# A change to a kernel

A Trainium2 kernel in Tile. Each change is traced through the code before it is run; then its result is given, and at the end why.

## The inputs

From the reference program:

~~~python
D_MODEL = 1024
BATCH = 1
SEQ = 256
DEPTH = 2
N_A_LAYERS = DEPTH // 2
N_B_LAYERS = DEPTH - N_A_LAYERS
D_FF = ((8 * D_MODEL // 3 + 255) // 256) * 256
N_FFN_PER_LAYER = 2
POOL_WINDOWS = (2, 4, 8, 16)
POOL_GROUPS = len(POOL_WINDOWS)
POOL_GROUP_DIM = D_MODEL // POOL_GROUPS
ATTN_GROUPS = ((128, 1), (512, 4), (2048, 16))
N_ATTN_GROUPS = len(ATTN_GROUPS)
HEAD_DIM = 64
HEADS_PER_GROUP = D_MODEL // (2 * HEAD_DIM)
QKV_WIDTH = N_ATTN_GROUPS * HEADS_PER_GROUP * HEAD_DIM
O_WIDTH = HEADS_PER_GROUP * HEAD_DIM
ROPE_THETA = 10000.0
N_NORMS_PER_LAYER = 6
RMS_EPS = 1e-6
NEG_BIG = -1e30
kernel_name = "yoco_pool_dilated_attn_macaron"
_drawn_inputs = setup_inputs
def setup_inputs(seed: int = 0) -> dict:
    key = jax.random.key(seed)
    ks = jax.random.split(key, 16)
    f32 = jnp.float32
    def w(k, shape, fan_in):
        return jax.random.normal(k, shape, f32) * (fan_in ** -0.5)
    x = jax.random.normal(ks[0], (BATCH, SEQ, D_MODEL), f32)
    offset = jax.random.randint(ks[1], (BATCH, 1), 0, 1024, dtype=jnp.int32)
    positions = (jnp.arange(SEQ, dtype=jnp.int32)[None, :] + offset).astype(jnp.int32)
    norm_gain = 1.0 + 0.05 * jax.random.normal(ks[2], (DEPTH, N_NORMS_PER_LAYER, D_MODEL), f32)
    ffn_w_gate = w(ks[3], (DEPTH, N_FFN_PER_LAYER, D_MODEL, D_FF), D_MODEL)
    ffn_w_up = w(ks[4], (DEPTH, N_FFN_PER_LAYER, D_MODEL, D_FF), D_MODEL)
    ffn_w_down = w(ks[5], (DEPTH, N_FFN_PER_LAYER, D_FF, D_MODEL), D_FF)
    pool_w_in = w(ks[6], (N_A_LAYERS, D_MODEL, D_MODEL), D_MODEL)
    pool_w_group = w(ks[7], (N_A_LAYERS, POOL_GROUPS, POOL_GROUP_DIM, POOL_GROUP_DIM), POOL_GROUP_DIM)
    pool_scale = 1.0 + 0.1 * jax.random.normal(ks[8], (N_A_LAYERS, D_MODEL), f32)
    pool_w_out = w(ks[9], (N_A_LAYERS, D_MODEL, D_MODEL), D_MODEL)
    kv_norm_gain = 1.0 + 0.05 * jax.random.normal(ks[10], (D_MODEL,), f32)
    w_k = w(ks[11], (D_MODEL, QKV_WIDTH), D_MODEL)
    w_v = w(ks[12], (D_MODEL, QKV_WIDTH), D_MODEL)
    attn_w_q = w(ks[13], (N_B_LAYERS, D_MODEL, QKV_WIDTH), D_MODEL)
    attn_w_o = w(ks[14], (N_B_LAYERS, O_WIDTH, D_MODEL), O_WIDTH)
    return {
        "x": x, "positions": positions, "norm_gain": norm_gain,
        "ffn_w_gate": ffn_w_gate, "ffn_w_up": ffn_w_up, "ffn_w_down": ffn_w_down,
        "pool_w_in": pool_w_in, "pool_w_group": pool_w_group, "pool_scale": pool_scale,
        "pool_w_out": pool_w_out, "kv_norm_gain": kv_norm_gain, "w_k": w_k, "w_v": w_v,
        "attn_w_q": attn_w_q, "attn_w_o": attn_w_o,
    }
def setup_inputs(seed=0):
    import zlib
    import numpy as np
    out = dict(_drawn_inputs(seed))
    spreads = {}
    factors = {}
    for name, (base, spread) in spreads.items():
        noise = np.random.default_rng([zlib.crc32(name.encode()), seed]).standard_normal(out[name].shape)
        drawn = base * np.exp(spread * noise) if base else spread * noise
        out[name] = __import__('jax').numpy.asarray(drawn.astype(out[name].dtype))
    for name, factor in factors.items():
        out[name] = (out[name] * factor).astype(out[name].dtype)
    return out
~~~

## The kernel

This version passes the check below. Parts that the changes do not touch are left out, as marked.

~~~python
import math
from contextlib import ExitStack, nullcontext
import numpy as np
import concourse.bass as bass
import concourse.tile as tile
from concourse import mybir
from concourse._compat import with_exitstack
from concourse.masks import make_identity
F32 = mybir.dt.float32
F32R = mybir.dt.float32r
BF16 = mybir.dt.bfloat16
I32 = mybir.dt.int32
AF = mybir.ActivationFunctionType
ALU = mybir.AluOpType
PSUM = bass.MemoryType.PSUM
P = 128
S = 256
D = 1024
FF = 2816
NF = FF // P
KC = D // P
POOL_WINDOWS = (2, 4, 8, 16)
NG = 5
TAIL = 6
DMA_SUMS = (2, 3)
WARM = 64
EPS = 1e-6
MAGIC = 12582912.0
SIN_MAX = 3.1415925
def two_pi_parts():
    parts, rest = [], 2.0 * math.pi
    for _ in range(4):
        e = math.floor(math.log2(abs(rest)))
        q = 2.0 ** (e - 7)
        c = math.floor(rest / q) * q
        parts.append(c)
        rest -= c
    return parts
@with_exitstack
def trunk_kernel(ctx: ExitStack, tc: tile.TileContext, x, pos, gains, pscale, ws, wq, invf, amask, pmat, icnt, out):
    nc = tc.nc
    cp = ctx.enter_context(tc.tile_pool(name="cp", bufs=1))
    rawp = ctx.enter_context(tc.tile_pool(name="rawp", bufs=3))
    xyp = ctx.enter_context(tc.tile_pool(name="xyp", bufs=2))
    hlp = ctx.enter_context(tc.tile_pool(name="hlp", bufs=6))
    atp = ctx.enter_context(tc.tile_pool(name="atp", bufs=2))
    s8p = ctx.enter_context(tc.tile_pool(name="s8p", bufs=5))
    s4p = ctx.enter_context(tc.tile_pool(name="s4p", bufs=1))
    gp = ctx.enter_context(tc.tile_pool(name="gp", bufs=1))
    sc4 = ctx.enter_context(tc.tile_pool(name="sc4", bufs=2))
    sc2 = ctx.enter_context(tc.tile_pool(name="sc2", bufs=7))
    sc1 = ctx.enter_context(tc.tile_pool(name="sc1", bufs=1))
    st = ctx.enter_context(tc.tile_pool(name="st", bufs=4))
    accp = ctx.enter_context(tc.tile_pool(name="accp", bufs=4, space=PSUM))
    gup = ctx.enter_context(tc.tile_pool(name="gup", bufs=2, space=PSUM))
    tpp = ctx.enter_context(tc.tile_pool(name="tpp", bufs=2, space=PSUM))
    h = [cp.tile([P, D], F32, name=f"h{i}") for i in range(2)]
    for k in range(2):
        nc.sync.dma_start(h[0][:, k * 512 : (k + 1) * 512], x[0:P, k * 512 : (k + 1) * 512])
    first_units = []
    ident = cp.tile([P, P], F32, name="ident")
    make_identity(nc, ident)
    nhalf = cp.tile([P, 1], F32, name="nhalf")
    nc.gpsimd.memset(nhalf, -0.5)
    zeros = cp.tile([P, P], BF16, name="zeros")
    nc.vector.memset(zeros, 0.0)
    warm = gup.tile([P, 512], F32, tag="gu", name="warm")
    for _ in range(WARM):
        nc.tensor.matmul(warm[:, 0:P], zeros, zeros, start=True, stop=True)
    block_no = [0]
    last = {}
    def load_raw(pool=rawp, tag="raw", raw=None, at=None):
        b = block_no[0]
        raw = pool.tile([P, 2, 1024], F32, tag=tag, name=f"{tag}{b}") if raw is None else raw
        for k in range(2) if at is None else (at,):
            last["dma"] = nc.sync.dma_start(raw[:, k], ws[b, :, k * 1024 : (k + 1) * 1024])
        block_no[0] += at != 0
        return raw
    def parts(raw, k, n=1024, xy=False):
        pool, tag = (xyp, "xy") if xy else (hlp, "hl")
        hl = pool.tile([P, 2, 1024], F32R, tag=tag, name="hl")
        nc.scalar.copy(hl[:, 0, :n], raw[:, k, :n])
        last["dve"] = nc.vector.tensor_sub(hl[:, 1, :n], raw[:, k, :n], hl[:, 0, :n])
        return hl[:, 0], hl[:, 1]
    def form(raw):
        hi, lo = [hlp.tile([P, 2, 1024], F32R, tag="hl", name=f"hl_{z}") for z in ("hi", "lo")]
        nc.scalar.copy(hi, raw)
        last["dve"] = nc.vector.tensor_sub(lo, raw, hi)
        return [(hi[:, k], lo[:, k]) for k in range(2)]
    def load_units(n, xy=False):
        units = []
        for b in range(n // 2):
            raw = load_raw()
            units += [parts(raw, k, xy=xy and b == 0) for k in range(2)]
        return units
    def load_form():
        return form(load_raw())
    def load_q_raw(pr, b):
        raw = rawp.tile([P, 2, 1024], F32, tag="raw", name=f"rawq{pr}{b}")
        nc.sync.dma_start(raw[:, :, :768], wq[pr * 2 + b])
        return raw
    def mm(o, l, r, start, stop):
        nc.tensor.matmul(o, l, r, start=start, stop=stop)
    def proj_mm(o, aT, i, units, n, nk=8, only=None):
        per = nk // len(units)
        for q, u in enumerate(units):
            if only is not None and q != only:
                continue
            for k in range(per):
                kc = q * per + k
                lo, hi = k * n, (k + 1) * n
                t = slice(i * P, (i + 1) * P)
                mm(o, aT[:, 0, kc, t], u[0][:, lo:hi], kc == 0, False)
                mm(o, aT[:, 0, kc, t], u[1][:, lo:hi], False, False)
                mm(o, aT[:, 1, kc, t], u[0][:, lo:hi], False, kc == nk - 1)
    def row_mm(f, l_hi, l_lo, u, first, last):
        mm(f[0], l_hi, u[0][:, 0:512], first, False)
        mm(f[1], l_hi, u[0][:, 512:1024], first, False)
        mm(f[0], l_hi, u[1][:, 0:512], False, False)
        mm(f[1], l_hi, u[1][:, 512:1024], False, False)
        mm(f[0], l_lo, u[0][:, 0:512], False, last)
        mm(f[1], l_lo, u[0][:, 512:1024], False, last)
    def half_mm(f, k, l_hi, l_lo, u, first, last):
        n = slice(k * 512, (k + 1) * 512)
        mm(f[k], l_hi, u[0][:, n], first, False)
        mm(f[k], l_hi, u[1][:, n], False, False)
        mm(f[k], l_lo, u[0][:, n], False, last)
    def in_turn(key):
        return tc.issue_after(last[key].ins) if key in last else nullcontext()
    def load_gain(idx, tag):
        g = gp.tile([P, D], F32, tag=tag, name=f"gain_{tag}_{idx}")
        for k in range(2):
            c = slice(k * 512, (k + 1) * 512)
            with in_turn("dma"):
                nc.sync.dma_start(g[:, c], gains[idx : idx + 1, c].to_broadcast([P, 512]))
        return g
    def rstd_of(halves, name):
        ss = st.tile([P, 2], F32, tag="ss", name=f"ss_{name}")
        for k in range(2):
            jk = sc1.tile([P, 512], BF16, tag="junk", bufs=1, name=f"jk_{name}{k}")
            nc.scalar.activation(jk, halves[k], AF.Square, scale=1.0 / 32.0, accum_out=ss[:, k : k + 1])
        ms = st.tile([P, 1], F32, tag="ms", name=f"ms_{name}")
        nc.vector.scalar_tensor_tensor(ms, ss[:, 0:1], EPS, ss[:, 1:2], op0=ALU.add, op1=ALU.add)
        rs = st.tile([P, 1], F32, tag="rs", name=f"rs_{name}")
        nc.gpsimd.tensor_tensor(rs, ms, nhalf, op=ALU.pow)
        return rs
    def post(i, f, gain, half, name, done=None):
        rs = rstd_of(f, f"p{name}{i}")
        y = sc4.tile([P, D], F32, tag="y", name=f"y_{name}{i}")
        for k in range(2):
            c = slice(k * 512, (k + 1) * 512)
            if half:
                nc.vector.scalar_tensor_tensor(y[:, c], f[k], 0.5, gain[:, c], op0=ALU.mult, op1=ALU.mult)
            else:
                nc.vector.tensor_mul(y[:, c], f[k], gain[:, c])
        for k in range(2):
            c = slice(k * 512, (k + 1) * 512)
            nc.vector.scalar_tensor_tensor(h[i][:, c], y[:, c], rs, h[i][:, c], op0=ALU.mult, op1=ALU.add)
            if done is not None:
                done(i, c)
    def transposed(i, src, dst, name, sums=None):
        for b in range(2):
            tp = tpp.tile([P, 4, P], F32, tag="tp", name=f"tp_{name}{i}{b}")
            for c in range(4):
                k = b * 4 + c
                nc.tensor.transpose(tp[:, c], src[:, k * P : (k + 1) * P], ident)
            d = dst[:, :, b * 4 : b * 4 + 4, i * P : (i + 1) * P]
            nc.scalar.copy(d[:, 0], tp)
            nc.vector.tensor_sub(d[:, 1], tp, d[:, 0])
            if sums is not None:
                sums.tp[i, b] = tp
    class Sums:
        def __init__(self, name):
            self.name = name
            self.out = atp.tile([P, 4, 2, 4, P], F32R, tag="aT", name=f"S_{name}")
            self.a, self.tp = {}, {}
        def tmp(self, k):
            return sc2.tile([P, 4, P], F32, tag="w2", name=f"sum_{self.name}{k}")
        def add(self, i):
            for b in range(2):
                self.add_half(i, b, self.tp.pop((i, b)))
        def add_half(self, i, b, tp):
            a = self.a
            if (i, b) != (1, 1):
# ... lines 185 to 190 left out
            if (i, b) == (1, 1):
                nc.vector.tensor_sub(a[1, 0], tp, a[1, 0])
                self.parts(0, a[1, 0])
                nc.vector.scalar_tensor_tensor(a[0, 0], a[0, 0], -1.0, a[1, 0], op0=ALU.mult, op1=ALU.subtract)
                self.parts(1, a[0, 0])
                nc.vector.scalar_tensor_tensor(a[0, 1], a[0, 1], -1.0, a[0, 0], op0=ALU.mult, op1=ALU.subtract)
                self.parts(3, a[0, 1])
        def parts(self, k, src):
            nc.scalar.copy(self.out[:, k, 0], src)
            nc.vector.tensor_sub(self.out[:, k, 1], src, self.out[:, k, 0])
    def row_rstd(i, name):
        return rstd_of([h[i][:, 0:512], h[i][:, 512:1024]], f"q{name}{i}")
    def norm(i, gain, name, rs=None, split=True):
        rs = row_rstd(i, name) if rs is None else rs
        y = sc4.tile([P, D], F32, tag="y", name=f"n_{name}{i}")
        for k in range(2):
            c = slice(k * 512, (k + 1) * 512)
            nc.vector.tensor_mul(y[:, c], h[i][:, c], gain[:, c])
        nc.vector.tensor_scalar_mul(y[:, 0:512], y[:, 0:512], rs)
        if split:
            nc.scalar.mul(y[:, 512:1024], y[:, 512:1024], rs)
        else:
            nc.vector.tensor_scalar_mul(y[:, 512:1024], y[:, 512:1024], rs)
        return y
    def pre(i, gain, aT, name):
        transposed(i, norm(i, gain, name), aT, name)
    def new_aT(name):
        return atp.tile([P, 2, KC, S], F32R, tag="aT", name=f"aT_{name}")
    def acc_pair(name):
        return [accp.tile([P, 512], F32, tag="acc", name=f"acc_{name}{k}") for k in range(2)]
    def ffn(n, aT, sums, boundary, middle=None, late=None):
        h2 = [s8p.tile([P, 2, 4, S], F32R, tag="s8", name=f"h2_{n}_{c}") for c in range(NG)]
        h2.append(s4p.tile([P, 2, 2, S], F32R, tag="s4", name=f"h2_{n}_{NG}"))
        act, prod = {}, {}
        def temp(name):
            return sc2.tile([P, 512], F32, tag="w2", name=f"{name}_{n}")
        def gate(c, i, g):
            w = g.shape[-1]
            act[c, i] = temp(f"s{c}{i}")
            nc.scalar.activation(act[c, i][:, :w], g, AF.Silu)
        def up(c, i, u):
            w = u.shape[-1]
            prod[c, i] = temp(f"m{c}{i}")
            nc.vector.tensor_mul(prod[c, i][:, :w], u, act[c, i][:, :w])
        def turn(c, i, nt=4):
            tp = tpp.tile([P, 4, P], F32, tag="tp", name=f"htp_{n}_{c}{i}")
            for k in range(nt):
                nc.tensor.transpose(tp[:, k], prod[c, i][:, k * P : (k + 1) * P], ident)
            d = h2[c][:, :, :nt, i * P : (i + 1) * P]
            nc.scalar.copy(d[:, 0], tp[:, :nt])
            nc.vector.tensor_sub(d[:, 1], tp[:, :nt], d[:, 0])
        def both(ps, units, qs=range(4)):
            for q in qs:
                for i in range(2):
                    proj_mm(ps[i], aT, i, units, 512, only=q)
        def bank():
            return accp.tile([P, 512], F32, tag="acc", name=f"st{n}")
        def product(ps, a, units, start):
            for k in range(4):
                u = [z[:, (k % 2) * 512 : (k % 2) * 512 + 512] for z in units[k // 2]]
# ... lines 251 to 259 left out
        def plain(i, j):
            return lambda z, k: aT[:, z, j * 4 + k, i * P : (i + 1) * P]
        def summed(s):
            return lambda z, k: sums.out[:, s, z, k]
        def add(dst, src, k):
            if k in DMA_SUMS:
                nc.gpsimd.dma_start(dst, src, accum_op=ALU.add)
            else:
                nc.vector.tensor_add(dst, dst, src)
        def pair(c, turns):
            g = [gup.tile([P, 512], F32, tag="gu", name=f"g_{n}_{c}{i}") for i in range(2)]
            us = load_form()
            both(g, us + us, (0,))
            turns[0]()
            both(g, us + us, (1,))
            x, y = [load_raw(xyp, "xy") for _ in range(2)]
            px = bank()
            product(px, plain(0, 0), form(x), True)
            p1 = temp("p1")
            nc.scalar.copy(p1, px)
            turns[1]()
            z = load_raw()
            add(x, y, 0)
            py = bank()
            product(py, summed(0), form(x), True)
            p5 = temp("p5")
            nc.scalar.copy(p5, py)
            us = load_form()
            both(g, us + us, (2, 3))
            for i in range(2):
                gate(c + 1, i, g[i])
            add(x, z, 1)
            product(px, summed(1), form(x), False)
            u1 = temp("u1")
            nc.scalar.copy(u1, px)
            product(py, summed(3), form(z), False)
            c01 = temp("c01")
            nc.vector.scalar_tensor_tensor(c01, py, -1.0, u1, op0=ALU.mult, op1=ALU.subtract)
            add(y, z, 2)
            g = [gup.tile([P, 512], F32, tag="gu", name=f"u_{n}_{c}{i}") for i in range(2)]
            us = load_form()
            both(g, us + us, (0, 1))
            product(px, summed(2), form(y), False)
            c11 = temp("c11")
            nc.vector.scalar_tensor_tensor(c11, px, -1.0, p5, op0=ALU.mult, op1=ALU.subtract)
            w = load_raw()
            pz = bank()
            product(pz, plain(0, 1), form(w), True)
            nc.vector.tensor_add(p1, pz, p1)
            gate(c, 0, p1)
            up(c, 0, c01)
            add(x, w, 3)
            product(px, plain(1, 1), form(x), False)
            gate(c, 1, px)
            up(c, 1, c11)
            us = load_form()
            both(g, us + us, (2,))
            turn(c, 0)
            both(g, us + us, (3,))
            for i in range(2):
                up(c + 1, i, g[i])
        units = first_units + (load_units(4) if first_units else load_units(8, True))
        first_units[:] = []
        gu = [acc_pair(f"b{n}{i}") for i in range(2)]
        if n == 0:
            for z in range(2):
                both([gu[0][z], gu[1][z]], units[z * 4 : z * 4 + 4])
        for i in range(2):
            if n > 0:
                proj_mm(gu[i][0], aT, i, units[:4], 512)
                proj_mm(gu[i][1], aT, i, units[4:], 512)
            gate(0, i, gu[i][0])
            up(0, i, gu[i][1])
        pair(1, [lambda: turn(0, 0), lambda: turn(0, 1)])
        if middle is not None:
            middle()
        def turns12():
            turn(1, 1)
            turn(2, 0)
        pair(3, [turns12, lambda: turn(2, 1)])
        units = load_units(4)
        ps = [gup.tile([P, 512], F32, tag="gu", name=f"g_{n}_{NG}{i}") for i in range(2)]
# ... lines 342 to 355 left out
        def down(c, i, u):
            d = h2[c // 4][:, :, c % 4, i * P : (i + 1) * P]
            row_mm(f[i], d[:, 0], d[:, 1], u, c == 0, c == NF - 1)
# ... lines 359 to 366 left out
        for i in range(2):
            if i == 0 or n == 3:
                for k in range(2):
                    for t in range(TAIL):
                        c = NF - TAIL + t
                        d = h2[c // 4][:, :, c % 4, i * P : (i + 1) * P]
                        half_mm(f[i], k, d[:, 0], d[:, 1], tail[t], c == 0, c == NF - 1)
            else:
                for t in range(TAIL):
                    down(NF - TAIL + t, i, tail[t])
            boundary(i, f[i])
    class Bound:
        def __init__(self, n, post_idx, half, pre_idx, sums=False):
            self.n, self.half, self.idx = n, half, (post_idx, pre_idx)
            self.want, self.sums = sums, None
        def prepare(self):
            self.gpost = load_gain(self.idx[0], "post")
            self.gpre = load_gain(self.idx[1], "pre")
            self.aT = new_aT(self.n)
            self.sums = Sums(self.n) if self.want else None
        def first(self, i, f):
            post(i, f, self.gpost, self.half, self.n)
        def second(self, i):
            self.y = norm(i, self.gpre, self.n)
        def third(self, i):
            transposed(i, self.y, self.aT, self.n, self.sums)
            if self.sums is not None:
                self.sums.add(i)
        def __call__(self, i, f):
            self.first(i, f)
            self.second(i)
            self.third(i)
    gpre = load_gain(0, "pre")
    aT = new_aT("x")
    sums = Sums("x")
    with tc.manual_schedule(engines={mybir.EngineType.DVE, mybir.EngineType.Activation}):
        y = norm(0, gpre, "x")
        raws = [load_raw(at=0)]
        first_units += [parts(raws[0], 0, xy=True)]
        nc.sync.dma_start(h[1], x[P:, :])
        transposed(0, y, aT, "x", sums)
        rs = row_rstd(1, "x")
        load_raw(at=1, raw=raws[0])
        first_units += [parts(raws[0], 1, xy=True)]
        y = norm(1, gpre, "x", rs, False)
        raws.append(load_raw())
        first_units += [parts(raws[1], 0)]
        transposed(1, y, aT, "x", sums)
        first_units += [parts(raws[1], 1)]
    for i in range(2):
        sums.add(i)
    pi32 = cp.tile([P, 2], I32, name="pi32")
    ivf = cp.tile([P, 32], F32, name="ivf")
    posf = cp.tile([P, 2], F32, name="posf")
    ang = cp.tile([P, 2, 32], F32, name="ang")
    nt = cp.tile([P, 2, 32], F32, name="nt")
    ctab = cp.tile([P, 2, 2, 32], F32, name="ctab")
    stab = cp.tile([P, 2, 2, 32], F32, name="stab")
    wr = cp.tile([P, 2, 32], F32, name="wr")
    def rope_tables():
        with in_turn("dma"), in_turn("dve"):
# ... lines 428 to 441 left out
            nc.vector.tensor_scalar(ang, ang, SIN_MAX, -SIN_MAX, op0=ALU.min, op1=ALU.max)
            nc.scalar.activation(ctab[:, :, 0], nt, AF.Sin)
            nc.scalar.activation(stab[:, :, 1], ang, AF.Sin)
            nc.vector.tensor_copy(ctab[:, :, 1], ctab[:, :, 0])
            nc.vector.tensor_scalar_mul(stab[:, :, 0], stab[:, :, 1], -1.0)
    go = Bound("f00", 1, True, 2)
    ffn(0, aT, sums, go, rope_tables)
    aT = go.aT
    go = Bound("m0", 3, False, 4, True)
    go.prepare()
    psc = cp.tile([P, KC], F32, name="psc")
    with in_turn("dma"):
        nc.sync.dma_start(psc, pscale.rearrange("(k p) -> p k", p=P))
    ic = s4p.tile([P, 4, S], F32, tag="s4", name="ic")
    with in_turn("dma"):
        nc.sync.dma_start(ic, icnt.to_broadcast([P, 4, S]))
    pm = s8p.tile([P, 2, 4, S], F32R, tag="s8", name="pm")
    raw = rawp.tile([P, 2, 1024], F32, tag="raw", name="rawpm")
    for si in range(2):
        nc.sync.dma_start(raw[:, si], pmat[si])
    nc.vector.tensor_copy(pm, raw.rearrange("p u (g t) -> p u g t", g=4))
    u_hl = [s8p.tile([P, 2, D], F32R, tag="s8", name=f"u{i}") for i in range(2)]
    units = load_units(8, True)
    uu = [acc_pair(f"u{i}") for i in range(2)]
    def u_proj(i, n):
        proj_mm(uu[i][n], aT, i, units[n * 4 : n * 4 + 4], 512)
        d = u_hl[i][:, :, n * 512 : (n + 1) * 512]
        nc.scalar.copy(d[:, 0], uu[i][n])
        nc.vector.tensor_sub(d[:, 1], uu[i][n], d[:, 0])
    yT = [s8p.tile([P, 2, 4, S], F32R, tag="s8", name=f"yT{k}") for k in range(2)]
    wg = []
    ph = [None] * 4
    def pooled(g):
        pp = gup.tile([P, 2, S], F32, tag="gu", name=f"pp{g}")
        for c in range(2):
            w = slice(g * 256 + c * P, g * 256 + (c + 1) * P)
            mm(pp[:, c], u_hl[0][:, 0, w], pm[:, 0, g], True, False)
            mm(pp[:, c], u_hl[0][:, 1, w], pm[:, 0, g], False, False)
            mm(pp[:, c], u_hl[1][:, 0, w], pm[:, 1, g], False, False)
            mm(pp[:, c], u_hl[1][:, 1, w], pm[:, 1, g], False, True)
        pf = sc2.tile([P, 2, S], F32, tag="w2", name=f"pf{g}")
        nc.vector.tensor_mul(pf, pp, ic[:, g : g + 1, :].to_broadcast([P, 2, S]))
        ph[g] = sc4.tile([P, 2, 2, S], F32R, tag="y", name=f"ph{g}")
        nc.scalar.copy(ph[g][:, 0], pf)
        nc.vector.tensor_sub(ph[g][:, 1], pf, ph[g][:, 0])
    def grouped(g):
        yp = gup.tile([P, 2, S], F32, tag="gu", name=f"yp{g}")
# ... lines 489 to 496 left out
        for m in range(2):
            k = g * 2 + m
            d = yT[k // 4][:, :, k % 4, :]
            nc.scalar.mul(d[:, 0], yp[:, m], psc[:, k : k + 1])
            nc.vector.scalar_tensor_tensor(
                d[:, 1], yp[:, m], psc[:, k : k + 1], d[:, 0].bitcast(F32), op0=ALU.mult, op1=ALU.subtract
            )
    u_proj(0, 0)
    u_proj(0, 1)
    u_proj(1, 0)
    wg += load_units(2)
    pooled(0)
    pooled(1)
    u_proj(1, 1)
    grouped(0)
    grouped(1)
# ... lines 513 to 517 left out
    units = load_units(8, True)
    def wout(k, i):
        d = yT[k // 4][:, :, k % 4, i * P : (i + 1) * P]
        row_mm(f[i], d[:, 0], d[:, 1], units[k], k == 0, k == 7)
# ... lines 522 to 524 left out
    for i in range(2):
        if i == 0:
            for n in range(2):
                for k in range(8 - TAIL, 8):
                    d = yT[k // 4][:, :, k % 4, i * P : (i + 1) * P]
                    half_mm(f[i], n, d[:, 0], d[:, 1], units[k], k == 0, k == 7)
        else:
            for k in range(8 - TAIL, 8):
                wout(k, i)
        go(i, f[i])
    prev, go = go, Bound("f01", 5, True, 6, True)
    ffn(1, prev.aT, prev.sums, go)
    hk = []
    def kv_input():
        kvgain = load_gain(12, "post")
        hk.append(new_aT("hk"))
        for i in range(2):
            with in_turn("dve"):
                y = norm(i, kvgain, "kv")
            transposed(i, y, hk[0], "kv")
    prev, go = go, Bound("f10", 7, True, 8)
    ffn(2, prev.aT, prev.sums, go, None, kv_input)
    hkT = hk[0]
    aT = go.aT
    go = Bound("m1", 9, False, 10, True)
    go.prepare()
    def rope(src, i, nh, name):
        r = sc2.tile([P, nh, 2, 32], F32, tag="w2", name=f"ra_{name}")
        b = sc2.tile([P, nh, 2, 32], F32, tag="w2", name=f"rb_{name}")
        s4 = src.rearrange("p (h two d) -> p h two d", two=2, d=32)
        c4 = ctab[:, i : i + 1].to_broadcast([P, nh, 2, 32])
        nc.vector.tensor_mul(r, s4, c4)
        for z in range(2):
            sz = stab[:, i, z : z + 1].to_broadcast([P, nh, 32])
            nc.vector.tensor_mul(b[:, :, z], s4[:, :, 1 - z], sz)
        nc.vector.tensor_add(r, r, b)
        return r.rearrange("p h two d -> p (h two d)")
    kv0 = s8p.tile([P, 2, 4, S], F32, tag="s8", name="kv0")
    kv1 = s8p.tile([P, 2, 4, S], F32, tag="s8", name="kv1")
    kv2 = s8p.tile([P, 2, 4, S], F32, tag="s8", name="kv2")
    kT = [kv0[:, 0], kv0[:, 1], kv1[:, 0]]
    vt = [t.rearrange("p c s -> p (c s)").rearrange("p (i n) -> p i n", i=2) for t in (kv1[:, 1], kv2[:, 0], kv2[:, 1])]
    for g in range(3):
        units = load_units(4, g % 2 == 0)
        for i in range(2):
            ps = gup.tile([P, 512], F32, tag="gu", name=f"kp{g}{i}")
            proj_mm(ps, hkT, i, units, 512)
            r = rope(ps, i, 8, f"k{g}{i}")
            tp = tpp.tile([P, 4, P], F32, tag="tp", name=f"ktp{g}{i}")
            for c in range(4):
                nc.tensor.transpose(tp[:, c], r[:, c * P : (c + 1) * P], ident)
            nc.scalar.copy(kT[g][:, :, i * P : (i + 1) * P], tp)
    for g in range(3):
        units = load_units(4, g % 2 == 1)
        for i in range(2):
            ps = gup.tile([P, 512], F32, tag="gu", name=f"vp{g}{i}")
            proj_mm(ps, hkT, i, units, 512)
            nc.scalar.copy(vt[g][:, i], ps)
    qx = [s8p.tile([P, 2, 1024], F32, tag="s8", name=f"qT{k}") for k in range(2)]
    qx.append(s4p.tile([P, 2, 512], F32, tag="s4", name="qT2"))
    qT = [qx[g // 2][:, g % 2].rearrange("p (r s) -> p r s", r=4) for g in range(3)]
    q01 = qx[0].rearrange("p g (r s) -> p g r s", r=4)
    am = qx[2][:, 0].bitcast(BF16).rearrange("p (i k) -> p i k", i=2)
    pTt = [t.rearrange("p (c t) -> p c t", c=4) for t in (qx[1][:, 1, 0:512], qx[1][:, 1, 512:1024])]
    nc.gpsimd.dma_start(am, amask.rearrange("i p k -> p i k"))
    sc, probs, pT, vo = {}, {}, {}, {}
    oT, acc_f = [None, None], [None, None]
    qp, qr = {}, {}
    def score_mm(pr, i, pool=accp, tag="acc"):
        q = [t[:, pr] for t in qT]
        t = slice(i * P, (i + 1) * P)
        b = [pool.tile([P, 512], F32, tag=tag, name=f"sc{i}_{pr}{e}") for e in range(2)]
# ... lines 597 to 602 left out
    def masked(pr, i, e):
        p = sc2.tile([P, 512], F32, tag="w2", name=f"p{i}_{pr}{e}")
        nm = st.tile([P, 1], F32, tag="nm", name=f"nm{i}_{pr}{e}")
        nc.vector.tensor_tensor_reduce(
            p, sc[pr, i][e], am[:, i], -0.125, 3.0e38, op0=ALU.add, op1=ALU.min, accum_out=nm
        )
        probs[pr, i, e] = p, nm
    def exped(pr, i, e):
        p, nm = probs[pr, i, e]
        den = st.tile([P, 1], F32, tag="den", name=f"den{i}_{pr}{e}")
        nc.scalar.activation(p, p, AF.Exp, bias=nm, scale=-1.0, accum_out=den)
        probs[pr, i, e] = p, den
    def over_sum(pr, i, e):
        p, den = probs[pr, i, e]
        rd = st.tile([P, 1], F32, tag="rd", name=f"rd{i}_{pr}{e}")
        nc.vector.reciprocal(rd, den)
        nc.vector.tensor_scalar_mul(p, p, rd)
    def p_turn(pr, i):
        for e in range(2):
            tp = tpp.tile([P, 4, P], F32, tag="tp", name=f"ptp{i}_{pr}{e}")
            for c in range(4):
                nc.tensor.transpose(tp[:, c], probs[pr, i, e][0][:, c * P : (c + 1) * P], ident)
            pT[pr, i, e] = tp
    def p_copy(pr, i, e):
        nc.scalar.copy(pTt[e], pT[pr, i, e])
    def value_mm(pr, i):
        if oT[i] is None:
            oT[i] = sc4.tile([P, 2, 4, P], F32R, tag="y", name=f"oT{i}")
        ob = gup.tile([P, 512], F32, tag="gu", name=f"ob{i}_{pr}")
        for c, (g, j) in enumerate(((0, 0), (0, 1), (1, i), (2, i))):
            for e in range(2):
                n = slice((2 * pr + e) * 64, (2 * pr + e) * 64 + 64)
                mm(ob[e * 64 : e * 64 + 64, 0:P], vt[g][:, j, n], pTt[e][:, c], c == 0, c == 3)
        nc.scalar.copy(oT[i][:, 0, pr], ob[:, 0:P])
        nc.vector.tensor_sub(oT[i][:, 1, pr], ob[:, 0:P], oT[i][:, 0, pr])
    def o_proj(i, *chunks):
        if chunks[0] == 0:
            acc_f[i] = acc_pair(f"o{i}")
        for k in chunks:
            row_mm(acc_f[i], oT[i][:, 0, k], oT[i][:, 1, k], units[k], k == 0, k == 3)
    def q_proj(pr, i, half, units):
        if half == 0:
            qp[i] = accp.tile([P, 512], F32, tag="acc", name=f"qp{pr}{i}")
        for q in (2 * half, 2 * half + 1):
            proj_mm(qp[i][:, :384], aT, i, units, 384, only=q)
    def q_rope(pr, i):
        qr[pr, i] = rope(qp[i][:, :384], i, 6, f"q{pr}{i}")
    def q_turn(pr, i):
        tp = gup.tile([P, 4, P], F32, tag="gu", name=f"qtp{pr}{i}")
# ... lines 652 to 656 left out
    raws = []
    def next_raw(b):
        raws.append(load_q_raw(b // 2, b % 2) if b < 8 else load_raw())
    def high(b):
        z = []
        for k in range(2):
            pool, tag = (xyp, "xy") if b in (0, 4) else (hlp, "hl")
            hl = pool.tile([P, 2, 1024], F32R, tag=tag, name="hl")
# ... lines 665 to 668 left out
    def low(z):
        for hl, b, k, n in z:
            nc.vector.tensor_sub(hl[:, 1, :n], raws[b][:, k, :n], hl[:, 0, :n])
        return [(hl[:, 0], hl[:, 1]) for hl, *_ in z]
    def between(b, q, new, old):
        z = high(b)
        if b < 9:
# ... lines 676 to 696 left out
        engines={mybir.EngineType.PE, mybir.EngineType.DVE, mybir.EngineType.Activation}
    ):
        for b in range(3):
            next_raw(b)
        units = low(high(0)) + low(high(1))
# ... lines 702 to 716 left out
        raw = load_raw()
# ... lines 718 to 721 left out
        raw = load_raw()
# ... lines 723 to 737 left out
        o_proj(0, 3)
        go.first(0, acc_f[0])
        p_turn(3, 1)
        p_copy(3, 1, 0)
        p_copy(3, 1, 1)
        o_proj(1, 2)
        value_mm(3, 1)
        go.second(0)
        o_proj(1, 3)
    go.third(0)
    go(1, acc_f[1])
    def store(i, c):
        nc.sync.dma_start(out[i * P : (i + 1) * P, c], h[i][:, c])
    class Finish:
        def prepare(self):
            self.gpost = load_gain(11, "post")
        def __call__(self, i, f):
            post(i, f, self.gpost, True, "end", store)
    ffn(3, go.aT, go.sums, Finish())
def token_order():
    return np.array(sorted(range(S), key=lambda t: (t % 4, t % 16, t)))
def attention_mask(order):
    m = np.full((2, P, 512), -1e30, dtype=np.float32)
    for i in range(2):
        q = order[i * P : (i + 1) * P][:, None]
        k = order[None, :]
        m[i, :, 0:256][(k <= q) & (k >= q - 128)] = 0.0
        k = order[i * P : (i + 1) * P][None, :]
        m[i, :, 256:384][(k <= q) & (k % 4 == q % 4)] = 0.0
        m[i, :, 384:512][(k <= q) & (k % 16 == q % 16)] = 0.0
    return m
# ... lines 769 to 778 left out
def weight_stream(i):
    gate, up, down = i["ffn_w_gate"], i["ffn_w_up"], i["ffn_w_down"]
    units = []
    def cols(w, lo, n):
        a = w[:, lo : lo + n].reshape(4, 2, P, n).transpose(0, 2, 1, 3).reshape(4, P, 2 * n)
        units.append(a)
    def ffn(layer, j):
        g, u = gate[layer, j], up[layer, j]
        def both(c):
            n = slice(c * 512, c * 512 + 512)
            blocks = []
            for w in (g[:, n], u[:, n]):
                a = w.reshape(2, 2, 2, P, 512).transpose(0, 1, 3, 2, 4).reshape(2, 2, P, 1024)
                blocks.append(a)
            return blocks
        cols(g, 0, 512)
        cols(u, 0, 512)
        for c in (1, 3):
            (x, w), (y, z) = both(c)
            sg, su = both(c + 1)
            units.extend([sg[0], x, y, z, sg[1], su[0], w, su[1]])
        cols(np.concatenate([gate[layer, j][:, NG * 512 :], up[layer, j][:, NG * 512 :]], axis=1), 0, 512)
        units.append(down[layer, j].reshape(NF, P, D))
# ... lines 802 to 820 left out
def kernel(**inputs):
# ... lines 822 to 828 left out
    gains = np.concatenate([i["norm_gain"].reshape(12, D), i["kv_norm_gain"].reshape(1, D)])
# ... lines 830 to 844 left out
    args = [
        nc.dram_tensor(f"in_{k}", a.shape, mybir.dt.from_np(a.dtype), kind="ExternalInput").ap()
        for k, a in arrays.items()
    ]
    args.append(nc.dram_tensor("out_0_dram", (S, D), F32, kind="ExternalOutput").ap())
# ... lines 850 to 857 left out
~~~

## The check

Each version is built for the chip and then run in the instruction-level simulator with its race detector on. The run must end, and the outputs must be finite and agree with the reference within bounds. A version can fail by a data race, a semaphore race, a deadlock, NaN or inf, wrong values, a read of memory that it has not written, or a refusal by the build. The simulator fills memory that was never written with NaN and refuses most reads of bytes that still belong to an earlier tile. Tile gives a tile its slot at its first write; tiles of one tag take their slots in the order in which the code first writes them, while other ready work may be reordered; a deadlock over slots is found when the kernel is built.

## Change 1, to the kernel above

~~~diff
--- before.py
+++ after.py
@@ -22,8 +22,10 @@
 POOL_WINDOWS = (2, 4, 8, 16)
 NG = 5
 TAIL = 6
+TURN_0, TURN_1 = 3, 0
 DMA_SUMS = (2, 3)
-WARM = 64
+WARM = 26
+FILL = 4
 EPS = 1e-6
 MAGIC = 12582912.0
 SIN_MAX = 3.1415925
@@ -65,8 +67,12 @@
     zeros = cp.tile([P, P], BF16, name="zeros")
     nc.vector.memset(zeros, 0.0)
     warm = gup.tile([P, 512], F32, tag="gu", name="warm")
-    for _ in range(WARM):
-        nc.tensor.matmul(warm[:, 0:P], zeros, zeros, start=True, stop=True)
+    def keep_warm(n):
+        for _ in range(n):
+            nc.tensor.matmul(warm[:, 0:P], zeros, zeros, start=True, stop=True)
+    keep_warm(WARM)
+    gfirst = gp.tile([P, D], F32, tag="pre", name="gain_first")
+    nc.sync.dma_start(gfirst[0:1], gains[0:1])
     block_no = [0]
     last = {}
     def load_raw(pool=rawp, tag="raw", raw=None, at=None):
@@ -99,8 +105,13 @@
         raw = rawp.tile([P, 2, 1024], F32, tag="raw", name=f"rawq{pr}{b}")
         nc.sync.dma_start(raw[:, :, :768], wq[pr * 2 + b])
         return raw
+    waiting = []
     def mm(o, l, r, start, stop):
-        nc.tensor.matmul(o, l, r, start=start, stop=stop)
+        last["mm"] = nc.tensor.matmul(o, l, r, start=start, stop=stop)
+    def run_waiting():
+        while waiting:
+            with tc.issue_after(last["mm"].ins):
+                waiting.pop(0)()
     def proj_mm(o, aT, i, units, n, nk=8, only=None):
         per = nk // len(units)
         for q, u in enumerate(units):
@@ -134,14 +145,17 @@
             with in_turn("dma"):
                 nc.sync.dma_start(g[:, c], gains[idx : idx + 1, c].to_broadcast([P, 512]))
         return g
-    def rstd_of(halves, name):
+    def mean_square(halves, name):
         ss = st.tile([P, 2], F32, tag="ss", name=f"ss_{name}")
         for k in range(2):
             jk = sc1.tile([P, 512], BF16, tag="junk", bufs=1, name=f"jk_{name}{k}")
             nc.scalar.activation(jk, halves[k], AF.Square, scale=1.0 / 32.0, accum_out=ss[:, k : k + 1])
         ms = st.tile([P, 1], F32, tag="ms", name=f"ms_{name}")
         nc.vector.scalar_tensor_tensor(ms, ss[:, 0:1], EPS, ss[:, 1:2], op0=ALU.add, op1=ALU.add)
-        rs = st.tile([P, 1], F32, tag="rs", name=f"rs_{name}")
+        return ms
+    def rstd_of(halves, name, rs=None):
+        ms = mean_square(halves, name)
+        rs = st.tile([P, 1], F32, tag="rs", name=f"rs_{name}") if rs is None else rs
         nc.gpsimd.tensor_tensor(rs, ms, nhalf, op=ALU.pow)
         return rs
     def post(i, f, gain, half, name, done=None):
@@ -198,27 +212,19 @@
         def parts(self, k, src):
             nc.scalar.copy(self.out[:, k, 0], src)
             nc.vector.tensor_sub(self.out[:, k, 1], src, self.out[:, k, 0])
-    def row_rstd(i, name):
-        return rstd_of([h[i][:, 0:512], h[i][:, 512:1024]], f"q{name}{i}")
-    def norm(i, gain, name, rs=None, split=True):
-        rs = row_rstd(i, name) if rs is None else rs
+    def h_halves(i):
+        return [h[i][:, 0:512], h[i][:, 512:1024]]
+    def norm(i, gain, name, rs):
         y = sc4.tile([P, D], F32, tag="y", name=f"n_{name}{i}")
         for k in range(2):
             c = slice(k * 512, (k + 1) * 512)
-            nc.vector.tensor_mul(y[:, c], h[i][:, c], gain[:, c])
-        nc.vector.tensor_scalar_mul(y[:, 0:512], y[:, 0:512], rs)
-        if split:
-            nc.scalar.mul(y[:, 512:1024], y[:, 512:1024], rs)
-        else:
-            nc.vector.tensor_scalar_mul(y[:, 512:1024], y[:, 512:1024], rs)
+            nc.vector.scalar_tensor_tensor(y[:, c], h[i][:, c], rs, gain[:, c], op0=ALU.mult, op1=ALU.mult)
         return y
-    def pre(i, gain, aT, name):
-        transposed(i, norm(i, gain, name), aT, name)
     def new_aT(name):
         return atp.tile([P, 2, KC, S], F32R, tag="aT", name=f"aT_{name}")
     def acc_pair(name):
         return [accp.tile([P, 512], F32, tag="acc", name=f"acc_{name}{k}") for k in range(2)]
-    def ffn(n, aT, sums, boundary, middle=None, late=None):
+    def ffn(n, aT, sums, boundary, middle=None, late=None, q=None):
         h2 = [s8p.tile([P, 2, 4, S], F32R, tag="s8", name=f"h2_{n}_{c}") for c in range(NG)]
         h2.append(s4p.tile([P, 2, 2, S], F32R, tag="s4", name=f"h2_{n}_{NG}"))
         act, prod = {}, {}
@@ -227,11 +233,16 @@
         def gate(c, i, g):
             w = g.shape[-1]
             act[c, i] = temp(f"s{c}{i}")
-            nc.scalar.activation(act[c, i][:, :w], g, AF.Silu)
+            nc.scalar.activation(act[c, i][:, :w], g, AF.Silu, scale=1.0 if q is None else q[:, i : i + 1])
         def up(c, i, u):
             w = u.shape[-1]
             prod[c, i] = temp(f"m{c}{i}")
-            nc.vector.tensor_mul(prod[c, i][:, :w], u, act[c, i][:, :w])
+            if q is None:
+                nc.vector.tensor_mul(prod[c, i][:, :w], u, act[c, i][:, :w])
+            else:
+                nc.vector.scalar_tensor_tensor(
+                    prod[c, i][:, :w], u, q[:, i : i + 1], act[c, i][:, :w], op0=ALU.mult, op1=ALU.mult
+                )
         def turn(c, i, nt=4):
             tp = tpp.tile([P, 4, P], F32, tag="tp", name=f"htp_{n}_{c}{i}")
             for k in range(nt):
@@ -318,16 +329,19 @@
             both(g, us + us, (3,))
             for i in range(2):
                 up(c + 1, i, g[i])
-        units = first_units + (load_units(4) if first_units else load_units(8, True))
-        first_units[:] = []
-        gu = [acc_pair(f"b{n}{i}") for i in range(2)]
         if n == 0:
-            for z in range(2):
-                both([gu[0][z], gu[1][z]], units[z * 4 : z * 4 + 4])
+            gu = opening()
+        else:
+            units = first_units + (load_units(4) if first_units else load_units(8, True))
+            first_units[:] = []
+            gu = [acc_pair(f"b{n}{i}") for i in range(2)]
         for i in range(2):
             if n > 0:
                 proj_mm(gu[i][0], aT, i, units[:4], 512)
-                proj_mm(gu[i][1], aT, i, units[4:], 512)
+                for j in range(4):
+                    proj_mm(gu[i][1], aT, i, units[4:], 512, only=j)
+                    if j == TURN_1:
+                        run_waiting()
             gate(0, i, gu[i][0])
             up(0, i, gu[i][1])
         pair(1, [lambda: turn(0, 0), lambda: turn(0, 1)])
@@ -374,47 +388,146 @@
             else:
                 for t in range(TAIL):
                     down(NF - TAIL + t, i, tail[t])
+                    if t == TURN_0:
+                        run_waiting()
             boundary(i, f[i])
     class Bound:
-        def __init__(self, n, post_idx, half, pre_idx, sums=False):
-            self.n, self.half, self.idx = n, half, (post_idx, pre_idx)
+        def __init__(self, n, post_idx, half, pre_idx, r, sums=False):
+            self.n, self.half, self.idx, self.old = n, half, (post_idx, pre_idx), r
             self.want, self.sums = sums, None
+            self.q = cp.tile([P, 2], F32, name=f"q_{n}")
+            self.r = cp.tile([P, 2], F32, name=f"r_{n}")
         def prepare(self):
             self.gpost = load_gain(self.idx[0], "post")
             self.gpre = load_gain(self.idx[1], "pre")
             self.aT = new_aT(self.n)
             self.sums = Sums(self.n) if self.want else None
         def first(self, i, f):
-            post(i, f, self.gpost, self.half, self.n)
+            self.y = []
+            def scaled(i, c):
+                if not self.y:
+                    self.y.append(sc4.tile([P, D], F32, tag="y", name=f"n_{self.n}{i}"))
+                nc.vector.scalar_tensor_tensor(
+                    self.y[0][:, c], h[i][:, c], self.old[:, i : i + 1], self.gpre[:, c], op0=ALU.mult, op1=ALU.mult
+                )
+            post(i, f, self.gpost, self.half, self.n, scaled)
         def second(self, i):
-            self.y = norm(i, self.gpre, self.n)
+            transposed(i, self.y[0], self.aT, self.n, self.sums)
         def third(self, i):
-            transposed(i, self.y, self.aT, self.n, self.sums)
+            z, old = slice(i, i + 1), self.old[:, i : i + 1]
+            ms = mean_square(h_halves(i), f"q{self.n}{i}")
+            nc.vector.scalar_tensor_tensor(ms, ms, old, old, op0=ALU.mult, op1=ALU.mult)
+            nc.gpsimd.tensor_tensor(self.q[:, z], ms, nhalf, op=ALU.pow)
+            nc.gpsimd.tensor_mul(self.r[:, z], self.q[:, z], old)
             if self.sums is not None:
                 self.sums.add(i)
         def __call__(self, i, f):
             self.first(i, f)
-            self.second(i)
-            self.third(i)
-    gpre = load_gain(0, "pre")
+            def rest():
+                self.second(i)
+                self.third(i)
+            waiting.append(rest)
+    rx = cp.tile([P, 2], F32, name="r_x")
     aT = new_aT("x")
     sums = Sums("x")
-    with tc.manual_schedule(engines={mybir.EngineType.DVE, mybir.EngineType.Activation}):
-        y = norm(0, gpre, "x")
-        raws = [load_raw(at=0)]
-        first_units += [parts(raws[0], 0, xy=True)]
-        nc.sync.dma_start(h[1], x[P:, :])
-        transposed(0, y, aT, "x", sums)
-        rs = row_rstd(1, "x")
-        load_raw(at=1, raw=raws[0])
-        first_units += [parts(raws[0], 1, xy=True)]
-        y = norm(1, gpre, "x", rs, False)
-        raws.append(load_raw())
-        first_units += [parts(raws[1], 0)]
-        transposed(1, y, aT, "x", sums)
-        first_units += [parts(raws[1], 1)]
-    for i in range(2):
-        sums.add(i)
+    def opening():
+        ones = sc2.tile([P, 512], F32, tag="w2", name="ones")
+        nc.gpsimd.memset(ones[0:1, 0:P], 1.0)
+        gb = [accp.tile([P, 512], F32, tag="acc", name=f"gain_x{k}") for k in range(2)]
+        raws, units = [], []
+        banks = [accp.tile([P, 512], F32, tag="acc", name=f"acc_b0{k}") for k in range(4)]
+        gu = [banks[0::2], banks[1::2]]
+        def mean_square_x(i):
+            ss = st.tile([P, 2], F32, tag="ss", name=f"ss_x{i}")
+            for k in range(2):
+                c = slice(k * 512, (k + 1) * 512)
+                jk = sc1.tile([P, 512], BF16, tag="junk", bufs=1, name=f"jk_x{i}{k}")
+                if i == 1 or k == 0:
+                    nc.scalar.activation(jk, h[i][:, c], AF.Square, scale=1.0 / 32.0, accum_out=ss[:, k : k + 1])
+                else:
+                    y = sc2.tile([P, 512], F32, tag="w2", name="sq_x")
+                    nc.vector.tensor_tensor_reduce(
+                        y, h[i][:, c], h[i][:, c], 1.0 / 1024.0, 0.0, op0=ALU.mult, op1=ALU.add, accum_out=ss[:, 1:2]
+                    )
+            ms = st.tile([P, 1], F32, tag="ms", name=f"ms_x{i}")
+            nc.vector.scalar_tensor_tensor(ms, ss[:, 0:1], EPS, ss[:, 1:2], op0=ALU.add, op1=ALU.add)
+            return ms
+        def rstd_x(i):
+            rs = rx[:, i : i + 1]
+            nc.gpsimd.tensor_tensor(rs, mean_square_x(i), nhalf, op=ALU.pow)
+            return rs
+        def rows(i, rs):
+            y = sc4.tile([P, D], F32, tag="y", name=f"n_x{i}")
+            for k in range(2):
+                c = slice(k * 512, (k + 1) * 512)
+                nc.vector.scalar_tensor_tensor(y[:, c], h[i][:, c], rs, gb[k], op0=ALU.mult, op1=ALU.mult)
+            return y
+        def turn_x(i, b, y):
+            tp = tpp.tile([P, 4, P], F32, tag="tp", name=f"tp_x{i}{b}")
+            for c in range(4):
+                k = b * 4 + c
+                nc.tensor.transpose(tp[:, c], y[:, k * P : (k + 1) * P], ident)
+            sums.tp[i, b] = tp
+        def parts_x(i, b):
+            d = aT[:, :, b * 4 : b * 4 + 4, i * P : (i + 1) * P]
+            nc.scalar.copy(d[:, 0], sums.tp[i, b])
+            nc.vector.tensor_sub(d[:, 1], sums.tp[i, b], d[:, 0])
+        def unit(j):
+            units.append(parts(raws[j // 2], j % 2, xy=j < 2))
+        def products(i, j):
+            o, u, t = gu[i][j // 4], units[j], slice(i * P, (i + 1) * P)
+            for z, k, v in ((0, 0, 0), (1, 0, 0), (0, 1, 0), (1, 1, 0), (0, 0, 1), (0, 1, 1)):
+                kc = j % 4 * 2 + k
+                r = u[v][:, k * 512 : (k + 1) * 512]
+                mm(o, aT[:, z, kc, t], r, j % 4 == 0 and (z, k, v) == (0, 0, 0), j % 4 == 3 and (k, v) == (1, 1))
+        with tc.manual_schedule(
+            engines={
+                mybir.EngineType.PE,
+                mybir.EngineType.DVE,
+                mybir.EngineType.Activation,
+                mybir.EngineType.SP,
+            }
+        ):
+            raws.append(load_raw())
+            nc.sync.dma_start(h[1], x[P:, :])
+            raws.extend(load_raw() for _ in range(2))
+            for k in range(2):
+                mm(gb[k], ones[0:1, 0:P], gfirst[0:1, k * 512 : (k + 1) * 512], True, True)
+            rs = rstd_x(0)
+            y = rows(0, rs)
+            turn_x(0, 0, y)
+            parts_x(0, 0)
+            turn_x(0, 1, y)
+            unit(0)
+            parts_x(0, 1)
+            keep_warm(FILL)
+            products(0, 0)
+            unit(1)
+            keep_warm(FILL)
+            products(0, 1)
+            keep_warm(FILL)
+            rs = rstd_x(1)
+            unit(2)
+            y = rows(1, rs)
+            sums.add(0)
+            unit(3)
+            raws.append(load_raw())
+            products(0, 2)
+            turn_x(1, 0, y)
+            parts_x(1, 0)
+            turn_x(1, 1, y)
+            parts_x(1, 1)
+            products(0, 3)
+            unit(4)
+            for j in range(4):
+                products(1, j)
+            for j in range(5, 8):
+                unit(j)
+            for i in range(2):
+                for j in range(4, 8):
+                    products(i, j)
+        sums.add(1)
+        return gu
     pi32 = cp.tile([P, 2], I32, name="pi32")
     ivf = cp.tile([P, 32], F32, name="ivf")
     posf = cp.tile([P, 2], F32, name="posf")
@@ -444,10 +557,10 @@
             nc.scalar.activation(stab[:, :, 1], ang, AF.Sin)
             nc.vector.tensor_copy(ctab[:, :, 1], ctab[:, :, 0])
             nc.vector.tensor_scalar_mul(stab[:, :, 0], stab[:, :, 1], -1.0)
-    go = Bound("f00", 1, True, 2)
+    go = Bound("f00", 1, True, 2, rx)
     ffn(0, aT, sums, go, rope_tables)
-    aT = go.aT
-    go = Bound("m0", 3, False, 4, True)
+    aT, qu = go.aT, go.q
+    go = Bound("m0", 3, False, 4, go.r, True)
     go.prepare()
     psc = cp.tile([P, KC], F32, name="psc")
     with in_turn("dma"):
@@ -463,11 +576,16 @@
     u_hl = [s8p.tile([P, 2, D], F32R, tag="s8", name=f"u{i}") for i in range(2)]
     units = load_units(8, True)
     uu = [acc_pair(f"u{i}") for i in range(2)]
-    def u_proj(i, n):
-        proj_mm(uu[i][n], aT, i, units[n * 4 : n * 4 + 4], 512)
+    def u_proj(i, n, turn=False):
+        for q in range(4):
+            proj_mm(uu[i][n], aT, i, units[n * 4 : n * 4 + 4], 512, only=q)
+            if turn and q == TURN_1:
+                run_waiting()
         d = u_hl[i][:, :, n * 512 : (n + 1) * 512]
-        nc.scalar.copy(d[:, 0], uu[i][n])
-        nc.vector.tensor_sub(d[:, 1], uu[i][n], d[:, 0])
+        nc.scalar.mul(d[:, 0], uu[i][n], qu[:, i : i + 1])
+        nc.vector.scalar_tensor_tensor(
+            d[:, 1], uu[i][n], qu[:, i : i + 1], d[:, 0].bitcast(F32), op0=ALU.mult, op1=ALU.subtract
+        )
     yT = [s8p.tile([P, 2, 4, S], F32R, tag="s8", name=f"yT{k}") for k in range(2)]
     wg = []
     ph = [None] * 4
@@ -502,7 +620,7 @@
                 d[:, 1], yp[:, m], psc[:, k : k + 1], d[:, 0].bitcast(F32), op0=ALU.mult, op1=ALU.subtract
             )
     u_proj(0, 0)
-    u_proj(0, 1)
+    u_proj(0, 1, True)
     u_proj(1, 0)
     wg += load_units(2)
     pooled(0)
@@ -531,22 +649,24 @@
         else:
             for k in range(8 - TAIL, 8):
                 wout(k, i)
+                if k == 8 - TAIL + TURN_0:
+                    run_waiting()
         go(i, f[i])
-    prev, go = go, Bound("f01", 5, True, 6, True)
-    ffn(1, prev.aT, prev.sums, go)
+    prev, go = go, Bound("f01", 5, True, 6, go.r, True)
+    ffn(1, prev.aT, prev.sums, go, q=prev.q)
     hk = []
     def kv_input():
         kvgain = load_gain(12, "post")
         hk.append(new_aT("hk"))
         for i in range(2):
             with in_turn("dve"):
-                y = norm(i, kvgain, "kv")
+                y = norm(i, kvgain, "kv", prev.r[:, i : i + 1])
             transposed(i, y, hk[0], "kv")
-    prev, go = go, Bound("f10", 7, True, 8)
-    ffn(2, prev.aT, prev.sums, go, None, kv_input)
+    prev, go = go, Bound("f10", 7, True, 8, go.r)
+    ffn(2, prev.aT, prev.sums, go, None, kv_input, prev.q)
     hkT = hk[0]
-    aT = go.aT
-    go = Bound("m1", 9, False, 10, True)
+    aT, qu = go.aT, go.q
+    go = Bound("m1", 9, False, 10, go.r, True)
     go.prepare()
     def rope(src, i, nh, name):
         r = sc2.tile([P, nh, 2, 32], F32, tag="w2", name=f"ra_{name}")
@@ -568,7 +688,10 @@
         units = load_units(4, g % 2 == 0)
         for i in range(2):
             ps = gup.tile([P, 512], F32, tag="gu", name=f"kp{g}{i}")
-            proj_mm(ps, hkT, i, units, 512)
+            for q in range(4):
+                proj_mm(ps, hkT, i, units, 512, only=q)
+                if i == 1 and q == TURN_1:
+                    run_waiting()
             r = rope(ps, i, 8, f"k{g}{i}")
             tp = tpp.tile([P, 4, P], F32, tag="tp", name=f"ktp{g}{i}")
             for c in range(4):
@@ -580,6 +703,9 @@
             ps = gup.tile([P, 512], F32, tag="gu", name=f"vp{g}{i}")
             proj_mm(ps, hkT, i, units, 512)
             nc.scalar.copy(vt[g][:, i], ps)
+    for i in range(2):
+        for t in (ctab, stab):
+            nc.vector.tensor_scalar_mul(t[:, i], t[:, i], qu[:, i : i + 1])
     qx = [s8p.tile([P, 2, 1024], F32, tag="s8", name=f"qT{k}") for k in range(2)]
     qx.append(s4p.tile([P, 2, 512], F32, tag="s4", name="qT2"))
     qT = [qx[g // 2][:, g % 2].rearrange("p (r s) -> p r s", r=4) for g in range(3)]
@@ -742,8 +868,8 @@
         p_copy(3, 1, 1)
         o_proj(1, 2)
         value_mm(3, 1)
+        o_proj(1, 3)
         go.second(0)
-        o_proj(1, 3)
     go.third(0)
     go(1, acc_f[1])
     def store(i, c):
@@ -753,7 +879,7 @@
             self.gpost = load_gain(11, "post")
         def __call__(self, i, f):
             post(i, f, self.gpost, True, "end", store)
-    ffn(3, go.aT, go.sums, Finish())
+    ffn(3, go.aT, go.sums, Finish(), q=go.q)
 def token_order():
     return np.array(sorted(range(S), key=lambda t: (t % 4, t % 16, t)))
 def attention_mask(order):
~~~

### Trace

1. The diff, in order.
- Constants: WARM 64 to 26, FILL, TURN_0, TURN_1.
- `keep_warm` on `warm` (gup "gu"); `gfirst` (gp "pre"), row 0 only.
- `mm` records `last["mm"]`; `run_waiting` drains a list behind it.
- `mean_square` split from `rstd_of`; `norm` becomes one instruction per half and takes `rs`.
- `ffn` gets `q`: `gate` and `up` scale by it; n == 0 calls `opening()`; `run_waiting` placed in the first projections and in the tail.
- `Bound`: `q_`, `r_` tiles in cp; `first` now also writes an `n_` tile (sc4 "y") inside `post`; `second` transposes; `third` computes q and r; `__call__` defers the last two.
- `opening`: manual schedule over PE, DVE, Activation, SP; six "acc" tiles.
- `u_proj` scales by `qu`; `kv_input` uses `prev.r`; the K loop runs the waiting list; `ctab`, `stab` are scaled.
- Attention end: `go.second(0)` moves behind `o_proj(1, 3)`.

2. The algebra. `first` makes y = h·old·gain. `third` makes ms = (mean h² + eps)·old² and q = ms^-0.5, which is r_new/old; r = q·old = r_new. Projections of y times q per token equal projections of the normed row. In `pair`, each output row block belongs to one i, so a per-row factor after the sums is right. For queries, `ctab` and `stab` are scaled after the K ropes have read them; Tile orders that write after those reads. The algebra closes.

3. `gfirst` and `gb`. Is anything unwritten read? `ones[0:1, 0:P]` is memset, `gfirst[0:1]` is loaded, and the matmul reads only `ones[0:1, 0:P]` and `gfirst[0:1, ...]`, K = 1. `rows` then reads h in SBUF and `gb[k]` in PSUM, one PSUM tensor, which the Trainium skill's PSUM page allows for VectorE. Nothing unwritten.

4. "acc" has 4 slots. First writes: gb0, gb1, then banks[0] (`products(0, 0)`), banks[1] (`products(1, 0)`), banks[2] (`products(0, 4)`), banks[3] (`products(1, 4)`). The fifth needs gb0 free: its last reader is `rows(1, rs)`, emitted earlier. `gu[0] = banks[0::2]` is banks 0 and 2, matching `gu[i][j // 4]`. Closed.

5. Other slots in `opening`. rawp has 3: blocks 0 to 2, and the fourth load follows `unit(0)` and `unit(1)`, which free block 0. Units 0 and 1 take the two "xy" slots, units 2 to 7 the six "hl" slots. tpp has 2: tp(0,0) and tp(0,1) are popped in `sums.add(0)`, emitted before `turn_x(1, 0)`. Part of `add_half` is left out, but every tile involved is used up earlier in emission order. The start flag falls only on j % 4 == 0 with (0,0,0), stop on the last triple (1,1,1) at j % 4 == 3. `tensor_tensor_reduce` with scale 1/1024 and start 0.0 uses the operand order of `masked`. No cycle appears.

6. The waiting list at an ordinary boundary. sc4 is `tc.tile_pool(name="sc4", bufs=2)`. For i = 0, `post` writes `y_` (slot A), then at k = 0 `scaled` first writes `n_` (slot B). `run_waiting` at t == 3 of the i = 1 tail transposes `n_`, freeing B. For i = 1, `y_` and `n_` again take the two. The second rest runs in the next stage at j == 0 of i = 0 (in K, at i = 1 of the `hkT` projection), before any token half 1 of that aT is read. So two slots suffice if no other "y" tile is alive.

7. Who else uses sc4 "y"? `ph` in the pool stage: `pooled(0)` comes after `u_proj(0, 1, True)` has drained the list. `norm` for kv: the f01 rest ran at the start of ffn 2. The remaining user is `value_mm`: `oT[i] = sc4.tile([P, 2, 4, P], F32R, tag="y", ...)`, one per i, so attention holds both slots. Does `go.first(0, ...)` still fit there?

8. Attention end, emitted inside `tc.manual_schedule` with engines PE, DVE and Activation:
```
o_proj(0, 3)
go.first(0, acc_f[0])
p_turn(3, 1) ... o_proj(1, 2)
value_mm(3, 1)
o_proj(1, 3)
go.second(0)
```
At `go.first(0)`, oT[0] has its last read in `o_proj(0, 3)`, so slot A can be freed. oT[1] already exists: the printed `o_proj(1, 2)` reads chunk 2, and the lines that wrote its earlier chunks are among those left out. If oT[1] were not yet written, `o_proj(1, 2)` would read nothing written, so it is alive in slot B. `value_mm(3, 1)` still writes its chunk 3, and `o_proj(1, 3)` reads it.

9. The DVE stream, by hand.
- `y_m10[:, 0:512]`, then `y_m10[:, 512:1024]`: first write takes slot A.
- k = 0: h[0][:, 0:512] is updated from y_m10.
- k = 0, `done`: `scaled` first writes `n_m10[:, 0:512]`. It needs a slot.
- k = 1: h[0][:, 512:1024] is updated from y_m10.
- k = 1, `done`: `n_m10[:, 512:1024]`.
- later, `value_mm(3, 1)`: `nc.vector.tensor_sub(oT[1][:, 1, 3], ...)`.

Slot A is free only after the k = 1 update reads y_m10, an instruction behind the waiting one on the same DVE stream. Slot B is free only after `o_proj(1, 3)`, whose matmuls read `oT[1][:, 1, 3]`, which comes from the `tensor_sub` also behind it on DVE. Both exits lead back behind the write of n_m10.

10. Could the scheduler get out by reordering? DVE is named in the manual schedule, so its order is the written one. Before the change `first` was only `post`, needing one "y" slot; the norm's tile came in `second`, after all reads of y_m10, so it reused slot A. Moving `second` later leaves the new `n_` inside `first`. ffn's left-out lines do not bear on this, and sc4's count is unchanged in the diff.

11. Remaining places. atp "aT" still holds at most two live tiles at each boundary. `rx` columns are written by GpSimd before `rows` and before Bound f00. The GpSimd `tensor_mul` after `pow` works on the same partitions, with Tile ordering it. Nothing there comes sooner.

12. Forecast. The cycle of step 9 holds on every schedule that respects the written DVE order, and a slot deadlock is found when the kernel is built, before any value is computed. Three "y" tiles (oT[1], y_m10, n_m10) need two slots at once. Expected: deadlock.

Verdict before the run: it deadlocks (chance of passing: 4 in 100).

### Result

The version deadlocked.

~~~text
DeadlockException: Deadlock detected!
Tile xy127_6483 (needed by I-6484, InstDMACopy from kernel.py::82) is waiting for a slot of tag 'xy' of pool 'xyp' (bufs=2); all of that tag's slots are held by hl_6055, hl_6058.
Tile hl_6293 (needed by I-6294, InstTensorCopy from kernel.py::88) is waiting for a slot of tag 'hl' (without tag= or offset=, a tile's tag is its name) of pool 'hlp' (bufs=6); all of that tag's slots are held by hl_6006, hl_6137, hl_6140, hl_6281, hl_6284, hl_6290.
Tile n_m10_6187 (needed by I-6188, InstTensorScalarPtr from kernel.py::410) is waiting for a slot of tag 'y' of pool 'sc4' (bufs=2); all of that tag's slots are held by oT1_5702, y_m10_6183.
Tile raw130_6538 (needed by I-6539, InstDMACopy from kernel.py::82) is waiting for a slot of tag 'raw' of pool 'rawp' (bufs=3); all of that tag's slots are held by raw125_6287, raw126_6445, raw129_6515.
If the tiles on a line above must be live at the same time, raise bufs= for their tag or give some of them another tag.
  line 976, in kernel: with tile.TileContext(nc) as tc:
~~~

## Trying a fix

Steps 8 and 9 found it: `n_m10_6187` waits on `sc4` tag `y` (bufs=2), held by `oT1_5702` and `y_m10_6183`; the other lines are later stages. The scaled row must start after both reads of `y_m10`, so it can inherit that slot without enlarging the pool.

~~~diff
--- before.py
+++ after.py
@@ -411,5 +411,7 @@
                     self.y[0][:, c], h[i][:, c], self.old[:, i : i + 1], self.gpre[:, c], op0=ALU.mult, op1=ALU.mult
                 )
-            post(i, f, self.gpost, self.half, self.n, scaled)
+            post(i, f, self.gpost, self.half, self.n)
+            for k in range(2):
+                scaled(i, slice(k * 512, (k + 1) * 512))
         def second(self, i):
             transposed(i, self.y[0], self.aT, self.n, self.sums)
~~~

On DVE both halves of h are now updated before `n_m10` is first written, so it takes the slot of `y_m10` while `oT1` keeps the other until `o_proj(1, 3)`. Values and tile sizes stay the same, and every `Bound` gets the same order. The remaining risk is a fault hidden behind this one: `go.second(0)` inside the manual schedule, the deferred rest in `ffn(3, ...)`, or a race that only the simulator shows. Chance of passing: 86 in 100.

The patched version passed the check.

The passing run confirms that `y_m10` and `n_m10` can share one slot once both updates of `h[0]` precede the scaling; the patched version was not run on a chip. The patch cures the fault. It gives up scaling each half straight after its update, at every `Bound`, though only the attention end had a third live tile. `q`, `r` and the deferred rests stay. No other place needs mending.

## Why change 1 failed

A tile takes its slot at its first write, and `sc4 = ctx.enter_context(tc.tile_pool(name="sc4", bufs=2))` gives tag "y" two. `scaled`, called by `done(i, c)`, put such a write between two reads of another "y" tile, on an engine whose order is fixed. At the attention end `oT[1]` held the other slot, and its last reads, the matmuls of `o_proj(1, 3)`, need a `tensor_sub` that stands behind that write on DVE. Before the change the norm's tile came in `go.second(0)`, after every read of that tile, and so could inherit its slot.

On a chip. The build stops while the instructions are being ordered, so no program exists and nothing reaches a chip.

The trace in hindsight. Step 9 decided the case, with the count in step 12.

Step 5 has a false detail: "stop on the last triple (1,1,1)". The triples are (0,0,0), (1,0,0), (0,1,0), (1,1,0), (0,0,1), (0,1,1), so the last is (0,1,1). The condition `(k, v) == (1, 1)` still holds there alone.

Step 8 inferred that `oT[1]` was alive from the printed `o_proj(1, 2)`, since its first writes are left out; the message confirms it. Step 5's pass over `add_half` rests partly on left-out lines; the patched version, which passed, keeps those lines.

Step 7 calls `value_mm` the remaining user of tag "y", but `rows` in `opening` also takes two such tiles (`n_x0`, `n_x1`); both are transposed within `opening`, so the forecast is not affected.

To carry over. When a change moves a tile's first write earlier, between the reads of another tile of the same tag, count the tiles of that tag live at that point, and check under `manual_schedule` whether each holder's last use stands behind the new write on the same engine, or is on another engine but waits for an instruction that stands behind it.
